# Residual adds shared between the Vector engine and GpSimd, and a finer hand-over of the last FFN output tiles into the norm

A Trainium2 kernel in raw Bass, reviewed for correctness before it was run.

## The reference

~~~python
import math
import jax, jax.numpy as jnp
from jax import lax
import numpy as np
D_MODEL = 2048
BATCH = 1
SEQ = 256
DEPTH = 1
DEC_BATCH = 1
DEC_SEQ = 256
PAST_LEN = 128
HEAD_DIM = 128
NA_HEADS = 8
GQA_Q_HEADS = 8
GQA_KV_HEADS = 2
GRID_W = 64
NA_ROWS_MAX = 8
NA_COLS = 16
NA_QCOL_BLOCK = 16
NA_KCOL_BLOCK = NA_QCOL_BLOCK + NA_COLS
Q_BLOCK = 128
ROPE_THETA = 10000.0
PLE_DIM = 256
D_FF = -(-8 * D_MODEL // (3 * 256)) * 256
RMS_EPS = 1e-6
NEG_INF = -1e30
NA_WIDTH = NA_HEADS * HEAD_DIM
GQA_Q_WIDTH = GQA_Q_HEADS * HEAD_DIM
GQA_KV_WIDTH = GQA_KV_HEADS * HEAD_DIM
IN_COLS = 3 * NA_WIDTH + GQA_Q_WIDTH + 2 * GQA_KV_WIDTH + 2 * D_MODEL
kernel_name = "hybrid_natten_gqa_sandwich_encoder"
def rmsnorm(x, g):
    xf = x.astype(jnp.float32)
    y = xf * lax.rsqrt(jnp.mean(xf * xf, axis=-1, keepdims=True) + RMS_EPS)
    return (y * g.astype(jnp.float32)).astype(x.dtype)
def neighbourhood_attention(q, k, v, rpb):
    B, S, H, Dh = q.shape
    rows = S // GRID_W
    kh = min(NA_ROWS_MAX, rows)
    n_cb = GRID_W // NA_QCOL_BLOCK
    scale = 1.0 / math.sqrt(Dh)
    qc = np.arange(GRID_W).reshape(n_cb, NA_QCOL_BLOCK)
    cs = np.clip(qc - NA_COLS // 2, 0, GRID_W - NA_COLS)
    kc0 = np.clip(np.arange(n_cb) * NA_QCOL_BLOCK - NA_COLS // 2, 0, GRID_W - NA_KCOL_BLOCK)
    kc = kc0[:, None] + np.arange(NA_KCOL_BLOCK)
    col_ok = (kc[:, None, :] >= cs[..., None]) & (kc[:, None, :] < cs[..., None] + NA_COLS)
    dc_idx = np.clip(kc[:, None, :] - qc[..., None], -(NA_COLS - 1), NA_COLS - 1) + NA_COLS - 1
    col_bias = rpb.astype(jnp.float32)[:, :, dc_idx]
    col_ok = jnp.asarray(col_ok)[None, None, :, :, None, :]
    qg = q.reshape(B, rows, n_cb, NA_QCOL_BLOCK, H, Dh)
    kg = k.reshape(B, rows, GRID_W, H, Dh)[:, :, kc]
    vg = v.reshape(B, rows, GRID_W, H, Dh)[:, :, kc]
    def row_step(r):
        rs = jnp.clip(r - kh // 2, 0, rows - kh)
        q_r = lax.dynamic_index_in_dim(qg, r, axis=1, keepdims=False)
        k_r = lax.dynamic_slice_in_dim(kg, rs, kh, axis=1)
        v_r = lax.dynamic_slice_in_dim(vg, rs, kh, axis=1)
        s = jnp.einsum('bjqhd,bijkhd->bhjqik', q_r, k_r,
                       preferred_element_type=jnp.float32) * scale
        dr_idx = rs + jnp.arange(kh) - r + NA_ROWS_MAX - 1
        bias = jnp.take(col_bias, dr_idx, axis=1).transpose(0, 2, 3, 1, 4)
        s = jnp.where(col_ok, s + bias[None], NEG_INF)
        pr = jax.nn.softmax(s, axis=(-2, -1))
        return jnp.einsum('bhjqik,bijkhd->bjqhd', pr.astype(v.dtype), v_r)
    out = lax.map(row_step, jnp.arange(rows))
    return out.transpose(1, 0, 2, 3, 4, 5).reshape(B, S, H * Dh)
def axial_rope(x):
    S = x.shape[1]
    t = jnp.arange(S)
    half = x.shape[-1] // 2
    inv_freq = ROPE_THETA ** (-jnp.arange(0, half, 2, dtype=jnp.float32) / half)
    xf = x.astype(jnp.float32)
    def rot(xs, pos):
        ang = pos.astype(jnp.float32)[:, None] * inv_freq[None, :]
        cos = jnp.concatenate([jnp.cos(ang), jnp.cos(ang)], axis=-1)[None, :, None, :]
        sin = jnp.concatenate([jnp.sin(ang), jnp.sin(ang)], axis=-1)[None, :, None, :]
        x1, x2 = jnp.split(xs, 2, axis=-1)
        return xs * cos + jnp.concatenate([-x2, x1], axis=-1) * sin
    y = jnp.concatenate([rot(xf[..., :half], t // GRID_W), rot(xf[..., half:], t % GRID_W)], axis=-1)
    return y.astype(x.dtype)
def gqa_attention(q, k, v):
    B, S, Hq, Dh = q.shape
    Hkv = k.shape[2]
    G = Hq // Hkv
    nb = S // Q_BLOCK
    scale = 1.0 / math.sqrt(Dh)
    qb = q.reshape(B, nb, Q_BLOCK, Hkv, G, Dh).transpose(1, 0, 2, 3, 4, 5)
    def block(q_blk):
        s = jnp.einsum('bqhgd,bkhd->bhgqk', q_blk, k, preferred_element_type=jnp.float32) * scale
        pr = jax.nn.softmax(s, axis=-1)
        return jnp.einsum('bhgqk,bkhd->bqhgd', pr.astype(v.dtype), v)
    o = lax.map(block, qb)
    return o.transpose(1, 0, 2, 3, 4, 5).reshape(B, S, Hq * Dh)
def encoder_layer(h, p_l, g_pre_mix, w_in, rpb, g_q, g_k, w_branch_a, w_branch_b, w_out,
                  g_post_mix, g_pre_ffn, w_ffn_in, w_ffn_out, g_post_ffn, w_ple, w_ple_gate, g_ple):
    B, S, _ = h.shape
    xn = rmsnorm(h, g_pre_mix)
    proj = xn @ w_in
    offs = np.cumsum([NA_WIDTH, NA_WIDTH, NA_WIDTH, GQA_Q_WIDTH, GQA_KV_WIDTH, GQA_KV_WIDTH, D_MODEL])
    qa, ka, va, qb, kb, vb, gate_a, gate_b = jnp.split(proj, offs, axis=-1)
    qa = qa.reshape(B, S, NA_HEADS, HEAD_DIM)
    ka = ka.reshape(B, S, NA_HEADS, HEAD_DIM)
    va = va.reshape(B, S, NA_HEADS, HEAD_DIM)
    qb = axial_rope(rmsnorm(qb.reshape(B, S, GQA_Q_HEADS, HEAD_DIM), g_q))
    kb = axial_rope(rmsnorm(kb.reshape(B, S, GQA_KV_HEADS, HEAD_DIM), g_k))
    vb = vb.reshape(B, S, GQA_KV_HEADS, HEAD_DIM)
    ya = neighbourhood_attention(qa, ka, va, rpb) @ w_branch_a
    yb = gqa_attention(qb, kb, vb) @ w_branch_b
    mix = (jax.nn.sigmoid(gate_a) * ya + jax.nn.sigmoid(gate_b) * yb) @ w_out
    h = h + rmsnorm(mix, g_post_mix)
    gu = rmsnorm(h, g_pre_ffn) @ w_ffn_in
    g, u = jnp.split(gu, 2, axis=-1)
    h = h + rmsnorm((jax.nn.silu(g) * u) @ w_ffn_out, g_post_ffn)
    e = p_l @ w_ple
    h = h + rmsnorm(jax.nn.sigmoid(h @ w_ple_gate) * e, g_ple)
    return h
def setup_inputs(seed: int = 0) -> dict:
    key = jax.random.key(seed)
    ks = jax.random.split(key, 24)
    f32 = jnp.float32
    def w(k, shape, fan_in):
        return jax.random.normal(k, shape, f32) * fan_in ** -0.5
    def gain(k, shape):
        return 1.0 + 0.1 * jax.random.normal(k, shape, f32)
    return {
        "x_prompt": jax.random.normal(ks[0], (BATCH, SEQ, D_MODEL), f32),
        "x_sample": jax.random.normal(ks[1], (DEC_BATCH, DEC_SEQ, D_MODEL), f32),
        "p_prompt": jax.random.normal(ks[2], (DEPTH, BATCH, SEQ, PLE_DIM), f32),
        "p_sample": jax.random.normal(ks[3], (DEPTH, DEC_BATCH, DEC_SEQ, PLE_DIM), f32),
        "g_pre_mix": gain(ks[4], (DEPTH, D_MODEL)),
        "w_in": w(ks[5], (DEPTH, D_MODEL, IN_COLS), D_MODEL),
        "rpb": 0.1 * jax.random.normal(ks[6], (DEPTH, NA_HEADS, 2 * NA_ROWS_MAX - 1, 2 * NA_COLS - 1), f32),
        "g_q": gain(ks[7], (DEPTH, HEAD_DIM)),
        "g_k": gain(ks[8], (DEPTH, HEAD_DIM)),
        "w_branch_a": w(ks[9], (DEPTH, NA_WIDTH, D_MODEL), NA_WIDTH),
        "w_branch_b": w(ks[10], (DEPTH, GQA_Q_WIDTH, D_MODEL), GQA_Q_WIDTH),
        "w_out": w(ks[11], (DEPTH, D_MODEL, D_MODEL), D_MODEL),
        "g_post_mix": gain(ks[12], (DEPTH, D_MODEL)),
        "g_pre_ffn": gain(ks[13], (DEPTH, D_MODEL)),
        "w_ffn_in": w(ks[14], (DEPTH, D_MODEL, 2 * D_FF), D_MODEL),
        "w_ffn_out": w(ks[15], (DEPTH, D_FF, D_MODEL), D_FF),
        "g_post_ffn": gain(ks[16], (DEPTH, D_MODEL)),
        "w_ple": w(ks[17], (DEPTH, PLE_DIM, D_MODEL), PLE_DIM),
        "w_ple_gate": w(ks[18], (DEPTH, D_MODEL, D_MODEL), D_MODEL),
        "g_ple": gain(ks[19], (DEPTH, D_MODEL)),
    }
def reference(x_prompt, x_sample, p_prompt, p_sample, g_pre_mix, w_in, rpb, g_q, g_k,
              w_branch_a, w_branch_b, w_out, g_post_mix, g_pre_ffn, w_ffn_in, w_ffn_out,
              g_post_ffn, w_ple, w_ple_gate, g_ple):
    h_p = x_prompt
    h_s = x_sample
    for i in range(DEPTH):
        lw = (g_pre_mix[i], w_in[i], rpb[i], g_q[i], g_k[i], w_branch_a[i], w_branch_b[i], w_out[i],
              g_post_mix[i], g_pre_ffn[i], w_ffn_in[i], w_ffn_out[i], g_post_ffn[i],
              w_ple[i], w_ple_gate[i], g_ple[i])
        h_p = encoder_layer(h_p, p_prompt[i], *lw)
        h_s = encoder_layer(h_s, p_sample[i], *lw)
    y_prompt = h_p
    y_sample = h_s
    return (y_prompt, y_sample)
_drawn_inputs = setup_inputs
def setup_inputs(seed=0):
    import zlib
    import numpy as np
    out = dict(_drawn_inputs(seed))
    spreads = {}
    factors = {}
    for name, (base, spread) in spreads.items():
        noise = np.random.default_rng([zlib.crc32(name.encode()), seed]).standard_normal(out[name].shape)
        drawn = base * np.exp(spread * noise) if base else spread * noise
        out[name] = __import__('jax').numpy.asarray(drawn.astype(out[name].dtype))
    for name, factor in factors.items():
        out[name] = (out[name] * factor).astype(out[name].dtype)
    return out
~~~

## The kernel before

This version passed the check below.

Parts that the change does not touch are left out, as marked.

~~~python
from contextlib import ExitStack
import numpy as np
import concourse.bass as bass
from concourse import mybir
F32 = mybir.dt.float32
F32R = mybir.dt.float32r
ALU = mybir.AluOpType
ACT = mybir.ActivationFunctionType
AX_X = mybir.AxisListType.X
P = 128
T = 512
GROUPS = 2
S = T // GROUPS
TT = T // P
D = 2048
KT = D // P
DH = 128
HEADS = 8
KV = 2
PER_KV = HEADS // KV
GRID = 64
NA_COLS = 16
NA_ROWS_MAX = 8
DF = 5632
FT = DF // P
CH = 4
CHUNKS = FT // CH
PLE = 256
EPS = 1e-6
SCALE = DH ** -0.5
NEG = -1e30
HALF = 8
PADC = 128
E_ROWS = 6
C_QA, C_KA, C_VA = 0, HEADS * DH, 2 * HEADS * DH
C_QB = 3 * HEADS * DH
C_KB = C_QB + HEADS * DH
C_VB = C_KB + KV * DH
C_GA = C_VB + KV * DH
C_GB = C_GA + D
HEAD_UNITS = 8
GROUP_UNITS = 2 + PER_KV * HEAD_UNITS
N_BRANCH = KV * GROUP_UNITS
N_OUT = N_BRANCH + KT
N_EMBED_A = N_OUT + KT
N_FFN = N_EMBED_A + 1
IN_UNITS, OUT_UNITS = 2 * CH, KT // 4
CHUNK_UNITS = IN_UNITS + OUT_UNITS
N_EMBED_B = N_FFN + CHUNKS * CHUNK_UNITS
N_PLE = N_EMBED_B + 1
N_END = N_PLE + KT
NORM_MIX = 1 + KV * (1 + PER_KV)
NORM_FFN_IN = NORM_MIX + 1
NORM_FFN = NORM_MIX + 2
NORM_PLE = NORM_MIX + 3
G_PRE, G_POST, G_FFN, G_PFFN, G_PLE = range(5)
B_SCORE, B_PT, B_NORM, B_MISC = 2, 4, 6, 7
IN_BANKS = (4, 5, 6, 7, 0, 1, 2, 3)
OUT_BANKS = (4, 0, 4, 0)
EMBED_A_BANKS = ((2, 3, 7, 0), (1, 2, 3, 7))
EMBED_B_BANKS = ((4, 5, 6, 7), (1, 2, 3, 4))
SCALED_BY_DVE = (0,)
Y_BY_POOL = (1, 4, 7, 10, 13)
Y_BY_DVE = tuple(k for k in range(KT) if k not in Y_BY_POOL)
SCALED_BY_POOL = tuple(k for k in range(KT) if k not in SCALED_BY_DVE)
B_H_NORM = 3
PLE_BANKS = (6, 7)
LAG = 5
X_SQ_BY_ACT = 12
X_PARTS = ((0, 1), (1, 4), (4, 8), (8, 12), (12, 16))
BIAS_PARTS = HEADS * E_ROWS * GRID // T
def shape_constants():
    half = DH // 2
    inv = (np.float32(10000.0) ** (-np.arange(0, half, 2, dtype=np.float32) / np.float32(half))).astype(np.float32)
    t = np.arange(T) % S
    ang = np.zeros((P, T), np.float32)
    for d in range(DH):
        pos = (t // GRID if d < half else t % GRID).astype(np.float32)
# ... lines 79 to 95 left out
def build(nc, xT, pT, gains, gains_qk, w_in, rpb, w_branch_a, w_branch_b, w_out, w_ffn_in, w_ffn_out,
          w_ple, w_ple_gate, rope_cos, rope_sin, rope_rot, flip, col_mask, ident, yT):
    ctx = ExitStack()
    with ctx:
        KB = 1024
        R_X = 16512
        R_Q = R_X + 64 * KB
        R_O = R_Q + 64 * KB
        R_W = R_O + 32 * KB
        R_S = R_W + 40 * KB
# ... lines 106 to 173 left out
        var = at("var", tiny + 64, [P, TT])
        rs = at("rs", tiny + 96, [P, TT])
        top = at("top", tiny + 128, [P, 2, TT])
        neg_top = at("neg_top", tiny + 160, [P, 2, TT])
        psum_p = at("psum_p", tiny + 192, [P, 2, TT])
        inv_p = at("inv_p", tiny + 224, [P, 2, TT])
        bank = ctx.enter_context(nc.psum_tensor("bank", [P, 8, T], F32))
        gate_dram = nc.dram_tensor("gate_dram", [KT, 2, P, T], F32, kind="Internal")
        embed_dram = nc.dram_tensor("embed_dram", [8, P, T], F32, kind="Internal")
        pad_dram = nc.dram_tensor("pad_dram", [HEADS * (2 * NA_ROWS_MAX - 1), PADC], F32, kind="Internal")
        def sem(name):
            return ctx.enter_context(nc.semaphore(name))
        raw_landed = [sem("raw_landed0"), sem("raw_landed1")]
        hi_ready = sem("hi_ready")
        lo_ready = sem("lo_ready")
        unit_done = sem("unit_done")
        unit_read = sem("unit_read")
        x_landed = [sem(f"x_landed{i}") for i in range(5)]
        const_landed = sem("const_landed")
        mask_landed = sem("mask_landed")
        ident_landed = sem("ident_landed")
        gains_landed = sem("gains_landed")
        ones_set = sem("ones_set")
        warmed = sem("warmed")
        pad_set = sem("pad_set")
# ... lines 199 to 261 left out
        mixed = sem("mixed")
        mix_hi_ready = sem("mix_hi_ready")
        mix_lo_ready = sem("mix_lo_ready")
        resid_landed = sem("resid_landed")
        p_landed = sem("p_landed")
        p_hi_ready = sem("p_hi_ready")
        p_lo_ready = sem("p_lo_ready")
        sq_ready = sem("sq_ready")
        sq_added = sem("sq_added")
        gained = sem("gained")
        scaled_v = sem("scaled_v")
        scaled_p = sem("scaled_p")
        resid_ready = sem("resid_ready")
        resid_hi_ready = sem("resid_hi_ready")
        resid_lo_ready = sem("resid_lo_ready")
        h_sq_ready = sem("h_sq_ready")
        h_sq_added = sem("h_sq_added")
        embed_half = sem("embed_half")
        embed_read = sem("embed_read")
        embed_stored = sem("embed_stored")
        embed_landed = sem("embed_landed")
        sums_zero = sem("sums_zero")
        silu_ready = sem("silu_ready")
        hid_ready = sem("hid_ready")
        hid_hi_ready = sem("hid_hi_ready")
        hid_lo_ready = sem("hid_lo_ready")
        ple_sig = sem("ple_sig")
        ple_ready = sem("ple_ready")
        y_scaled_v = sem("y_scaled_v")
        y_scaled_p = sem("y_scaled_p")
        y_ready_v = sem("y_ready_v")
        y_ready_p = sem("y_ready_p")
        y_stored = sem("y_stored")
        w_in_v = w_in.rearrange("(k p) n -> p k n", p=P)
        wa_v = w_branch_a.rearrange("(k p) n -> p k n", p=P)
        wb_v = w_branch_b.rearrange("(k p) n -> p k n", p=P)
        wo_v = w_out.rearrange("(k p) n -> p k n", p=P)
        wi_v = w_ffn_in.rearrange("(k p) n -> p k n", p=P)
        wf_v = w_ffn_out.rearrange("(k p) n -> p k n", p=P)
# ... lines 301 to 307 left out
        def _(sp):
            def fetch(n, half, src, shape=None):
                sp.wait_ge(lo_ready, 2 * n + half + 1)
                dst = w_raw[:, half] if shape is None else w_raw[:, half].rearrange("p s c -> p (s c)").rearrange(
                    "p (k c) -> p k c", k=shape)
                sp.dma_start(dst, src).then_inc(raw_landed[half], 16)
            def fetch_tall(n, view, col):
                for half in range(2):
                    fetch(n, half, view[:, half * HALF:(half + 1) * HALF, bass.ds(col, P)])
            for i, (first, end) in enumerate(X_PARTS):
                sp.dma_start(x_f[:, first:end], x_v[:, first:end]).then_inc(x_landed[i], 16)
                if i == 0:
                    fetch_tall(0, w_in_v, C_KB)
            sp.dma_start(ident_t[:], ident).then_inc(ident_landed, 16)
            sp.dma_start(mask_t[:], col_mask).then_inc(mask_landed, 16)
            sp.dma_start(flip_t[:], flip).then_inc(mask_landed, 16)
            sp.dma_start(cos_t[:], rope_cos).then_inc(const_landed, 16)
            sp.dma_start(sin_t[:], rope_sin).then_inc(const_landed, 16)
            sp.dma_start(rot_f[:], rope_rot).then_inc(const_landed, 16)
            for j in range(KV):
                n0 = j * GROUP_UNITS
# ... lines 329 to 345 left out
            for slot in range(2):
                sp.wait_ge(gate_stored[slot], 16 * KT)
            sp.wait_ge(head_lo_ready, KT)
            for slot in range(2):
                sp.dma_start(gate_in[:, slot], gate_dram.ap()[slot].rearrange("g p t -> p g t")).then_inc(
                    gate_landed[slot], 16)
            with sp.Fori(1, KT // 2) as i:
                for slot in range(2):
                    n = i * 2 + (N_BRANCH + slot)
                    fetch(n, 0, wa_v[:, :, bass.ds(i * 2 * P + slot * P, P)])
                    fetch(n, 1, wb_v[:, :, bass.ds(i * 2 * P + slot * P, P)])
                    sp.wait_ge(unit_read, n)
                    sp.dma_start(gate_in[:, slot], gate_dram.ap()[bass.ds(i * 2 + slot, 1)].rearrange(
                        "m g p t -> p (m g) t")).then_inc(gate_landed[slot], 16)
            for m in range(2):
                fetch_tall(N_OUT + m, wo_v, m * P)
            sp.wait_ge(mix_lo_ready, KT)
            sp.dma_start(p_f[:], p_v).then_inc(p_landed, 16)
            sp.dma_start(resid[:, 0:2], x_v[:, 0:2]).then_inc(resid_landed, 16)
            with sp.Fori(1, KT // 2) as i:
                for m in range(2):
                    fetch_tall(i * 2 + (N_OUT + m), wo_v, i * 2 * P + m * P)
                sp.dma_start(resid[:, bass.ds(i * 2, 2)], x_v[:, bass.ds(i * 2, 2)]).then_inc(resid_landed, 16)
            def fetch_embed(n, first):
                for half in range(2):
# ... lines 371 to 377 left out
                    for half in range(2):
                        fetch(n + u, half, wf_v[:, bass.ds(f + 2 * half, 2), u * 4 * P:(u + 1) * 4 * P], 2)
            fetch_embed(N_EMBED_A, 0)
            fetch_in(N_FFN, 0)
            with sp.Fori(1, CHUNKS) as c:
                n = c * CHUNK_UNITS + (N_FFN - OUT_UNITS)
                fetch_out(n, c * CH - CH)
                fetch_in(n + OUT_UNITS, c * CH)
            fetch_out(N_EMBED_B - OUT_UNITS, FT - CH)
            fetch_embed(N_EMBED_B, 8)
            for m in range(2):
                fetch_tall(N_PLE + m, wg_v, m * P)
            sp.wait_ge(resid_ready, KT + 8)
            sp.dma_start(sums[:, 0:8], embed_dram.ap().rearrange("m p t -> p m t")).then_inc(embed_landed, 16)
            with sp.Fori(1, KT // 2) as i:
                for m in range(2):
                    fetch_tall(i * 2 + (N_PLE + m), wg_v, i * 2 * P + m * P)
            for k in range(KT):
                if k in Y_BY_POOL:
                    sp.wait_ge(y_ready_p, Y_BY_POOL.index(k) + 1)
                else:
                    sp.wait_ge(y_ready_v, Y_BY_DVE.index(k) + 1)
                sp.dma_start(y_v[:, k], resid[:, k]).then_inc(y_stored, 16)
            sp.wait_ge(y_stored, 16 * KT)
        @block.gpsimd
        def _(pool):
            def root(q):
                pool.wait_ge(norm_var, q + 1)
                nc.gpsimd.tensor_tensor(rs[:], var[:], minus_half[:], ALU.pow).then_inc(norm_root, 1)
            nc.gpsimd.memset(rpb_pad[:], 0.0).then_inc(pad_set, 1)
            nc.gpsimd.memset(ones[:], 1.0).then_inc(ones_set, 1)
            nc.gpsimd.memset(minus_half[:], -0.5).then_inc(ones_set, 1)
            for k in range(X_SQ_BY_ACT):
                for i, (first, _) in enumerate(X_PARTS):
                    if k == first:
                        pool.wait_ge(x_landed[i], 16)
                nc.gpsimd.tensor_tensor(x_sq[:, k], x_f[:, k], x_f[:, k], ALU.mult).then_inc(x_sq_p, 1)
            pool.wait_ge(ones_set, 2)
            root(0)
            nc.gpsimd.memset(sq_sum[:], 0.0).then_inc(sq_added, 1)
            with pool.Fori(1, NORM_MIX) as q:
                root(q)
            root(NORM_MIX)
            def scale(which):
                pool.wait_ge(rstd_ready, 2 + 2 * which)
                for k in SCALED_BY_POOL:
                    pool.wait_ge(gained, which * KT + k + 1)
                    nc.gpsimd.tensor_tensor(sums[:, k], sums[:, k], rstd[:], ALU.mult).then_inc(scaled_p, 1)
            scale(0)
            root(NORM_FFN_IN)
            pool.wait_ge(resid_ready, KT)
            nc.gpsimd.memset(sums[:], 0.0).then_inc(sums_zero, 1)
            nc.gpsimd.memset(sq_sum[:], 0.0).then_inc(sq_added, 1)
            root(NORM_FFN)
            nc.gpsimd.memset(sq_sum[:], 0.0).then_inc(sq_added, 1)
            scale(1)
            root(NORM_PLE)
            pool.wait_ge(rstd_ready, 5)
            for i, k in enumerate(Y_BY_POOL):
                pool.wait_ge(gained, 2 * KT + k + 1)
                nc.gpsimd.tensor_tensor(sums[:, k], sums[:, k], rstd[:], ALU.mult).then_inc(y_scaled_p, 1)
                pool.wait_ge(y_scaled_p, i + 1)
                nc.gpsimd.tensor_tensor(resid[:, k], resid[:, k], sums[:, k], ALU.add).then_inc(y_ready_p, 1)
        @block.scalar
        def _(act):
            def split_hi(n, par, half, free=True):
                act.wait_ge(raw_landed[half], 16 * n + 16)
                nc.scalar.copy(w_hi[:, 2 * par + half], w_raw[:, half]).then_inc(hi_ready, 1)
            def next_hi(n, par):
                act.wait_ge(unit_done, n + 1)
                for half in range(2):
# ... lines 449 to 457 left out
            def x_hi(k):
# ... lines 459 to 461 left out
                nc.scalar.activation(act_hi[:, k], x_f[:, k], ACT.Identity,
                                     scale=g_t[:, G_PRE, k:k + 1]).then_inc(x_hi_ready, 1)
            split_hi(0, 0, 0)
            for k in range(KT):
# ... lines 466 to 484 left out
            def head_norm_inputs(n, g):
                act.wait_ge(unit_read, n + 2)
                nc.scalar.activation(qk_sq[:], qk_raw[:], ACT.Square).then_inc(qk_sq_ready, 1)
                nc.scalar.activation(qk_hi[:], qk_raw[:], ACT.Identity,
                                     scale=gqk_t[:, g:g + 1]).then_inc(qk_hi_ready, 1)
            def rope_high(e, dst):
                act.wait_ge(rope_done, e + 1)
                nc.scalar.copy(dst[:], rope_c[:]).then_inc(rope_hi_ready, 1)
            def na_high(n, dst):
                act.wait_ge(unit_read, n + 2)
                nc.scalar.copy(dst[:], qkv_f[:]).then_inc(na_hi_ready, 1)
            def exps(ready, value, src, which, scale, done):
                act.wait_ge(ready, value)
                for t in range(TT):
# ... lines 499 to 565 left out
            def give_gain(count, tile, gain):
                act.wait_ge(sq_ready, count + 1)
                nc.scalar.activation(tile, tile, ACT.Identity, scale=gain).then_inc(gained, 1)
            def square_and_gain(count, slot, starts, tile, gain):
                square(count, slot, starts, tile)
                give_gain(count, tile, gain)
            def out_tile(n, m, par):
                act.wait_ge(unit_read, n + 2)
                square_and_gain(m, par, 1, sums[:, bass.ds(m, 1)], g_t[:, G_POST, bass.ds(m, 1)])
                next_hi(n, par)
            with act.Fori(0, KT // 2 - 1) as i:
                for m in range(2):
                    out_tile(i * 2 + (N_OUT + m), i * 2 + m, m)
            act.wait_ge(p_landed, 16)
            nc.scalar.copy(p_hi[:], p_f[:]).then_inc(p_hi_ready, 1)
            for m in range(KT - 2, KT):
                out_tile(N_OUT + m, m, m % 2)
            def embed_part(first, count, banks):
                for i in range(count):
                    nc.scalar.copy(embed[:, first + i], bank[:, banks[i]]).then_inc(embed_read, 1)
            act.wait_ge(embed_half, 1)
            embed_part(0, 4, EMBED_A_BANKS[0])
            for k in range(KT):
                act.wait_ge(resid_ready, k + 1)
                nc.scalar.activation(act_hi[:, k], resid[:, k], ACT.Identity,
                                     scale=g_t[:, G_FFN, k:k + 1]).then_inc(resid_hi_ready, 1)
                nc.scalar.activation(sums[:, k], resid[:, k], ACT.Square).then_inc(h_sq_ready, 1)
                if k == 3:
                    act.wait_ge(unit_done, N_EMBED_A + 1)
                    split_hi(N_EMBED_A + 2, 0, 0)
                if k == 6:
                    split_hi(N_EMBED_A + 2, 0, 1)
            embed_part(4, 4, EMBED_A_BANKS[1])
            act.wait_ge(embed_read, 8)
            act.dma_start(embed_dram.ap().rearrange("m p t -> p m t"), embed[:]).then_inc(embed_stored, 16)
            def ffn_in(n, f, first=False):
                for i in range(CH):
# ... lines 603 to 605 left out
                    if ahead:
                        act.wait_ge(unit_done, n + 2)
                        split_hi(n + 3, 1 - par, 0)
                        split_hi(n + 3, 1 - par, 1)
                    act.wait_ge(unit_read, n + 2 * i + 1)
                    nc.scalar.activation(tmp[:, 0], tmp[:, 0], ACT.Silu).then_inc(silu_ready, 1)
                    if not ahead:
# ... lines 613 to 618 left out
                    if not ahead:
                        split_hi(n + 2 * i + 3, 1 - par, 1)
            def ffn_out(n):
                for u in range(OUT_UNITS):
                    next_hi(n + u, (N_FFN + u) % 2)
            ffn_in(N_FFN, 0, True)
            with act.Fori(1, CHUNKS) as c:
                n = c * CHUNK_UNITS + (N_FFN - OUT_UNITS)
                ffn_out(n)
                ffn_in(n + OUT_UNITS, c * CH)
            for u in range(OUT_UNITS):
                n = N_EMBED_B - OUT_UNITS + u
                next_hi(n, n % 2)
                act.wait_ge(unit_read, n + 1)
                for k in range(4 * u, 4 * u + 4):
                    square(KT + k, k % 2, 1, sums[:, k:k + 1])
                for k in range(4 * u, 4 * u + 4):
                    give_gain(KT + k, sums[:, k:k + 1], g_t[:, G_PFFN, k:k + 1])
            act.wait_ge(embed_half, 2)
            embed_part(0, 4, EMBED_B_BANKS[0])
            for k in range(KT):
                act.wait_ge(resid_ready, KT + k + 1)
                nc.scalar.copy(act_hi[:, k], resid[:, k]).then_inc(resid_hi_ready, 1)
                if k == 3:
                    act.wait_ge(unit_done, N_EMBED_B + 1)
                    split_hi(N_EMBED_B + 2, (N_EMBED_B + 2) % 2, 0)
                if k == 6:
                    split_hi(N_EMBED_B + 2, (N_EMBED_B + 2) % 2, 1)
            embed_part(4, 4, EMBED_B_BANKS[1])
            def ple_tile(n, m, par, slot, more=True):
                act.wait_ge(unit_done, n + 1)
                nc.scalar.activation(tmp[:, 0], bank[:, PLE_BANKS[slot]], ACT.Sigmoid).then_inc(ple_sig, 1)
                if more:
                    next_hi(n, par)
# ... lines 653 to 660 left out
        def _(dve):
            def split_lo(n, par, half):
                dve.wait_ge(hi_ready, 2 * n + half + 1)
                nc.vector.tensor_tensor(w_lo[:, 2 * par + half], w_raw[:, half],
                                        w_hi[:, 2 * par + half].bitcast(F32), ALU.subtract).then_inc(lo_ready, 1)
            def next_lo(n, par):
                for half in range(2):
                    split_lo(n + 2, par, half)
            def mean_square(q, width, src_bank):
                dve.wait_ge(norm_summed, q + 1)
                nc.vector.tensor_scalar(var[:], bank[:, src_bank, 0:TT], 1.0 / width, EPS, ALU.mult,
                                        ALU.add).then_inc(norm_var, 1)
            def diagonal(q, first=False):
                dve.wait_ge(norm_root, q + 1)
# ... lines 675 to 678 left out
            def evacuate(n, par, dst):
                dve.wait_ge(unit_done, n + 1)
                nc.vector.tensor_tensor(dst, bank[:, par], rstd[:], ALU.mult).then_inc(unit_read, 1)
            nc.vector.memset(top[:], 0.0).then_inc(lo_ready, 1)
            nc.vector.memset(neg_top[:], 0.0).then_inc(lo_ready, 1)
            nc.vector.memset(inv_p[:], 0.0).then_inc(unit_read, 1)
            dve.wait_ge(gains_landed, 32)
            def x_lo(k):
# ... lines 687 to 696 left out
            dve.wait_ge(x_sq_p, 8)
            nc.vector.tensor_tensor(x_sq[:, 0:4], x_sq[:, 0:4], x_sq[:, 4:8], ALU.add).then_inc(x_sq_added, 1)
            dve.wait_ge(x_sq_p, 12)
            dve.wait_ge(x_sq_added, 1)
            nc.vector.tensor_tensor(x_sq[:, 0:4], x_sq[:, 0:4], x_sq[:, 8:12], ALU.add).then_inc(x_sq_added, 1)
            dve.wait_ge(x_sq_s, 4)
            dve.wait_ge(x_sq_added, 2)
            nc.vector.tensor_tensor(x_sq[:, 0:4], x_sq[:, 0:4], x_sq_last[:], ALU.add).then_inc(x_sq_added, 1)
            dve.wait_ge(x_sq_added, 3)
            nc.vector.tensor_tensor(x_sq[:, 0:2], x_sq[:, 0:2], x_sq[:, 2:4], ALU.add).then_inc(x_sq_added, 1)
            dve.wait_ge(x_sq_added, 4)
            nc.vector.tensor_tensor(sq_sum[:], x_sq[:, 0], x_sq[:, 1], ALU.add).then_inc(x_sq_added, 1)
            split_lo(2, 0, 0)
            def bias_parts(first, end):
# ... lines 711 to 848 left out
            with dve.Fori(0, KT // 2) as i:
                for slot in range(2):
# ... lines 851 to 854 left out
                    nc.vector.tensor_tensor(mix_a[:], bank[:, 2 * slot], gate_in[:, slot, 0], ALU.mult)
                    nc.vector.tensor_tensor(mix_b[:], bank[:, 2 * slot + 1], gate_in[:, slot, 1], ALU.mult).then_inc(unit_read, 1)
                    dve.wait_ge(unit_read, n + 2)
                    nc.vector.tensor_tensor(mix_a[:], mix_a[:], mix_b[:], ALU.add).then_inc(mixed, 1)
                    next_lo(n, slot)
                    dve.wait_ge(mix_hi_ready, m + 1)
                    nc.vector.tensor_tensor(act_lo[:, bass.ds(m, 1)], mix_a[:].rearrange("p (a t) -> p a t", a=1),
                                            act_hi[:, bass.ds(m, 1)].bitcast(F32), ALU.subtract).then_inc(mix_lo_ready, 1)
                    dve.wait_ge(mix_lo_ready, m + 1)
            def add_square(count, slot, starts):
                dve.wait_ge(sq_ready, count + 1)
                dve.wait_ge(sq_added, count + starts)
                nc.vector.tensor_tensor(sq_sum[:], sq_sum[:], sq[:, slot], ALU.add).then_inc(sq_added, 1)
            def out_tile(n, m, par, more=True):
                dve.wait_ge(unit_done, n + 1)
                nc.vector.tensor_copy(sums[:, bass.ds(m, 1)], bank[:, par:par + 1]).then_inc(unit_read, 1)
                if more:
                    next_lo(n, par)
# ... lines 873 to 884 left out
            def residual(which, norm, norm_bank, gain_out, filler):
# ... lines 886 to 889 left out
                keep_rstd(norm, norm_bank, 2 + 2 * which)
                def scale(k):
                    dve.wait_ge(gained, which * KT + k + 1)
                    nc.vector.tensor_tensor(sums[:, k], sums[:, k], rstd[:], ALU.mult).then_inc(scaled_v, 1)
                def low(k):
                    dve.wait_ge(resid_hi_ready, which * KT + k + 1)
                    if gain_out is None:
                        nc.vector.tensor_tensor(act_lo[:, k], resid[:, k], act_hi[:, k].bitcast(F32),
                                                ALU.subtract).then_inc(resid_lo_ready, 1)
                    else:
                        nc.vector.scalar_tensor_tensor(act_lo[:, k], resid[:, k], g_t[:, gain_out, k:k + 1],
                                                       act_hi[:, k].bitcast(F32), ALU.mult,
                                                       ALU.subtract).then_inc(resid_lo_ready, 1)
                scale(SCALED_BY_DVE[0])
                for k in range(KT):
                    if k in SCALED_BY_DVE:
                        dve.wait_ge(scaled_v, which * len(SCALED_BY_DVE) + SCALED_BY_DVE.index(k) + 1)
                    else:
                        dve.wait_ge(scaled_p, which * len(SCALED_BY_POOL) + SCALED_BY_POOL.index(k) + 1)
                    nc.vector.tensor_tensor(resid[:, k], resid[:, k], sums[:, k], ALU.add).then_inc(resid_ready, 1)
                    if k + 1 in SCALED_BY_DVE:
                        scale(k + 1)
                    if k:
                        low(k - 1)
                    if k == 2:
                        split_lo(filler + 1, par, 1)
                    if k == 4:
                        split_lo(filler + 2, 1 - par, 0)
                    if k == 9:
                        split_lo(filler + 2, 1 - par, 1)
                low(KT - 1)
            dve.wait_ge(resid_landed, 16 * KT // 2)
            residual(0, NORM_MIX, B_NORM, G_FFN, N_EMBED_A)
            dve.wait_ge(h_sq_ready, KT)
            for i in range(1, 4):
                if i == 2:
                    next_lo(N_FFN, N_FFN % 2)
                if i > 1:
                    dve.wait_ge(h_sq_added, i - 1)
                nc.vector.tensor_tensor(sums[:, 0:4], sums[:, 0:4], sums[:, 4 * i:4 * i + 4], ALU.add).then_inc(h_sq_added, 1)
            dve.wait_ge(h_sq_added, 3)
            nc.vector.tensor_tensor(sums[:, 0:2], sums[:, 0:2], sums[:, 2:4], ALU.add).then_inc(h_sq_added, 1)
            dve.wait_ge(h_sq_added, 4)
            nc.vector.tensor_tensor(sq_sum[:], sums[:, 0], sums[:, 1], ALU.add).then_inc(h_sq_added, 1)
            next_lo(N_FFN + 1, (N_FFN + 1) % 2)
            mean_square(NORM_FFN_IN, D, B_H_NORM)
            diagonal(NORM_FFN_IN)
            keep_rstd(NORM_FFN_IN, B_H_NORM, 3)
            def ffn_in(n, f, first=False):
                for i in range(CH):
# ... lines 940 to 942 left out
                    dve.wait_ge(unit_done, n + 2 * i + 1)
                    nc.vector.tensor_tensor(tmp[:, 0], bank[:, b], rstd[:], ALU.mult).then_inc(unit_read, 1)
                    if not ahead:
                        next_lo(n + 2 * i, par)
                    dve.wait_ge(unit_done, n + 2 * i + 2)
                    nc.vector.tensor_tensor(tmp[:, 1], bank[:, IN_BANKS[2 * i + 1]], rstd[:], ALU.mult).then_inc(unit_read, 1)
                    dve.wait_ge(silu_ready, f + i + 1)
                    dve.wait_ge(unit_read, n + 2 * i + 2)
                    if not ahead:
                        dve.wait_ge(hid_lo_ready, f + i)
                    nc.vector.tensor_tensor(sq[:, 0], tmp[:, 0], tmp[:, 1], ALU.mult).then_inc(hid_ready, 1)
                    if not ahead:
                        split_lo(n + 2 * i + 3, 1 - par, 0)
                    dve.wait_ge(hid_hi_ready, f + i + 1)
                    nc.vector.tensor_tensor(hid_lo[:, i], sq[:, 0], hid_hi[:, i].bitcast(F32),
                                            ALU.subtract).then_inc(hid_lo_ready, 1)
                    if not ahead:
                        split_lo(n + 2 * i + 3, 1 - par, 1)
            def ffn_out(n, last):
                for u in range(OUT_UNITS):
                    dve.wait_ge(unit_done, n + u + 1)
                    for i in range(4):
                        m = 4 * u + i
                        ins = nc.vector.tensor_tensor(sums[:, m], sums[:, m], bank[:, OUT_BANKS[u] + i], ALU.add)
                    ins.then_inc(unit_read, 1)
                    if last:
                        if u < OUT_UNITS - 1:
                            next_lo(n + u, (n + u) % 2)
                        for i in range(4):
                            add_square(KT + 4 * u + i, (4 * u + i) % 2, 2)
                    else:
                        next_lo(n + u, (N_FFN + u) % 2)
            ffn_in(N_FFN, 0, True)
            dve.wait_ge(sums_zero, 1)
            with dve.Fori(1, CHUNKS) as c:
                n = c * CHUNK_UNITS + (N_FFN - OUT_UNITS)
                ffn_out(n, False)
                ffn_in(n + OUT_UNITS, c * CH)
            ffn_out(N_EMBED_B - OUT_UNITS, True)
            residual(1, NORM_FFN, 0, None, N_EMBED_B)
            dve.wait_ge(embed_landed, 16)
            dve.wait_ge(embed_read, 16)
            def ple_tile(n, m, par, slot, emb, more=True):
                dve.wait_ge(ple_sig, m + 1)
                nc.vector.tensor_tensor(sums[:, bass.ds(m, 1)], tmp[:, 0:1], emb, ALU.mult).then_inc(ple_ready, 1)
                if more:
                    next_lo(n, par)
# ... lines 990 to 1002 left out
            for i, k in enumerate(Y_BY_DVE + (None,)):
                if k is not None:
                    dve.wait_ge(gained, 2 * KT + k + 1)
                    nc.vector.tensor_tensor(sums[:, k], sums[:, k], rstd[:], ALU.mult).then_inc(y_scaled_v, 1)
                if i:
                    done = Y_BY_DVE[i - 1]
                    dve.wait_ge(y_scaled_v, i)
                    nc.vector.tensor_tensor(resid[:, done], resid[:, done], sums[:, done], ALU.add).then_inc(y_ready_v, 1)
        @block.tensor
        def _(pe):
            def unit(n, par, terms, fillers=0, gate=None, hooks=None, free=True,
                     half_sem=None):
                if free:
                    pe.wait_ge(unit_read, n - fillers)
                for idx, (b, hi, lo, start, stop) in enumerate(terms):
                    half, sub = divmod(idx, HALF)
# ... lines 1019 to 1028 left out
                    if half_sem is not None and idx == HALF - 1:
                        last.then_inc(half_sem, 1)
                last.then_inc(unit_done, 1)
            def tall(b):
                return [(b, act_hi[:, k], act_lo[:, k], k == 0, k == KT - 1) for k in range(KT)]
            def sum_tokens(src, b):
                for t in range(TT):
                    last = nc.tensor.matmul(bank[:, b, t:t + 1], src[:, t * P:(t + 1) * P], ones[:, 0:1],
                                            start=True, stop=True)
                last.then_inc(norm_summed, 1)
            def spread(q, b):
                pe.wait_ge(norm_diag, q + 1)
# ... lines 1041 to 1164 left out
            with pe.Fori(1, KT // 2) as i:
                for m in range(2):
                    unit(i * 2 + (N_OUT + m), m, tall(m))
            def embed_unit(n, banks, squares, norm, b, sum_at, spread_at, taken):
                terms = [(banks[half][m], p_hi[:, k], p_lo[:, k], k == 0, k == 1)
                         for half in range(2) for k in range(2) for m in range(4)]
# ... lines 1171 to 1173 left out
                def gate(idx):
                    if HALF <= idx < HALF + 4 and banks[1][idx - HALF] in banks[0]:
                        pe.wait_ge(embed_read, taken + banks[0].index(banks[1][idx - HALF]) + 1)
                unit(n, n % 2, terms, hooks={sum_at: sums_hook, spread_at: lambda: spread(norm, b)}, gate=gate,
                     free=False, half_sem=embed_half)
            pe.wait_ge(p_lo_ready, 1)
            pe.wait_ge(unit_read, N_EMBED_A)
            embed_unit(N_EMBED_A, EMBED_A_BANKS, KT + 1, NORM_MIX, B_NORM, 4, HALF, 0)
            def pair(n, banks, ready):
                for k in range(KT + LAG):
                    for u, idx in ((0, k), (1, k - LAG)):
# ... lines 1185 to 1197 left out
                        if idx == KT - 1:
                            last.then_inc(unit_done, 1)
            pair(N_FFN, IN_BANKS, 0)
            pe.wait_ge(embed_read, 8)
# ... lines 1202 to 1207 left out
            unit(N_FFN + 4, (N_FFN + 4) % 2, tall(IN_BANKS[4]), free=False)
            pe.wait_ge(unit_read, N_FFN + 1)
            for i in range(5, IN_UNITS):
                unit(N_FFN + i, (N_FFN + i) % 2, tall(IN_BANKS[i]), free=False)
# ... lines 1212 to 1216 left out
                    terms = [(OUT_BANKS[u] + m, hid_hi[:, k], hid_lo[:, k], k == 0, k == CH - 1)
                             for k in range(CH) for m in range(4)]
                    def gate(idx):
                        if idx % 4 == 0:
                            pe.wait_ge(hid_lo_ready, f + (idx // 4 + 1))
                    unit(n + u, (N_FFN + u) % 2, terms, fillers=1, gate=gate if u == 0 else None)
            with pe.Fori(1, CHUNKS) as c:
                n = c * CHUNK_UNITS + (N_FFN - OUT_UNITS)
                ffn_out(n, c * CH - CH)
                ffn_in(n + OUT_UNITS)
            ffn_out(N_EMBED_B - OUT_UNITS, FT - CH)
            pe.wait_ge(unit_read, N_EMBED_B - 1)
            embed_unit(N_EMBED_B, EMBED_B_BANKS, 2 * KT + 2, NORM_FFN, 0, HALF, 12, 8)
            pe.wait_ge(embed_read, 12)
            pair(N_PLE, PLE_BANKS, KT)
            with pe.Fori(1, KT // 2) as i:
                for m in range(2):
                    pe.wait_ge(ple_sig, i * 2 + (m - 1))
                    unit(i * 2 + (N_PLE + m), (N_PLE + m) % 2, tall(PLE_BANKS[m]), free=False)
            for i, (ready, value, src) in enumerate(((sq_added, 3 * KT + 1, sq_sum[:]),
                                                     (sq_ready, 3 * KT - 1, sq[:, 0]),
                                                     (sq_ready, 3 * KT, sq[:, 1]))):
                pe.wait_ge(ready, value)
                for t in range(TT):
                    last = nc.tensor.matmul(bank[:, 0, t:t + 1], src[:, t * P:(t + 1) * P], ones[:, 0:1],
                                            start=i == 0 and t == 0, stop=i == 2, skip_group_check=True)
            last.then_inc(norm_summed, 1)
            spread(NORM_PLE, 0)
def kernel(x_prompt, x_sample, p_prompt, p_sample, g_pre_mix, w_in, rpb, g_q, g_k, w_branch_a, w_branch_b,
# ... lines 1246 to 1269 left out
    aps = {name: nc.dram_tensor(name, a.shape, mybir.dt.from_np(a.dtype), kind="ExternalInput").ap()
           for name, a in feeds.items()}
    aps["yT"] = nc.dram_tensor("yT", (D, T), F32, kind="ExternalOutput").ap()
# ... lines 1273 to 1276 left out
~~~

## The change

The change shortens the serial stretch around the two residual norms. GpSimd, which already scales most `sums` tiles, also adds tiles 14 and 15 into `resid`. The ready count is split into one semaphore per producing engine, with `wait_resid` choosing between them. In the last FFN output unit each tile is handed to ScalarE as soon as it is summed, so squaring overlaps the remaining adds. The weight split moves behind those squares, and the norm's spread matmul is issued one term earlier.

~~~diff
--- before.py
+++ after.py
@@ -62,8 +62,10 @@
 SCALED_BY_DVE = (0,)
 Y_BY_POOL = (1, 4, 7, 10, 13)
 Y_BY_DVE = tuple(k for k in range(KT) if k not in Y_BY_POOL)
 SCALED_BY_POOL = tuple(k for k in range(KT) if k not in SCALED_BY_DVE)
+ADDED_BY_DVE = 14
+ADDED_BY_POOL = KT - ADDED_BY_DVE
 B_H_NORM = 3
 PLE_BANKS = (6, 7)
 LAG = 5
 X_SQ_BY_ACT = 12
@@ -182,8 +184,13 @@
         embed_dram = nc.dram_tensor("embed_dram", [8, P, T], F32, kind="Internal")
         pad_dram = nc.dram_tensor("pad_dram", [HEADS * (2 * NA_ROWS_MAX - 1), PADC], F32, kind="Internal")
         def sem(name):
             return ctx.enter_context(nc.semaphore(name))
+        def wait_resid(engine, which, k):
+            if k < ADDED_BY_DVE:
+                engine.wait_ge(resid_ready_v, which * ADDED_BY_DVE + k + 1)
+            else:
+                engine.wait_ge(resid_ready_p, which * ADDED_BY_POOL + k - ADDED_BY_DVE + 1)
         raw_landed = [sem("raw_landed0"), sem("raw_landed1")]
         hi_ready = sem("hi_ready")
         lo_ready = sem("lo_ready")
         unit_done = sem("unit_done")
@@ -270,9 +277,10 @@
         sq_added = sem("sq_added")
         gained = sem("gained")
         scaled_v = sem("scaled_v")
         scaled_p = sem("scaled_p")
-        resid_ready = sem("resid_ready")
+        resid_ready_v = sem("resid_ready_v")
+        resid_ready_p = sem("resid_ready_p")
         resid_hi_ready = sem("resid_hi_ready")
         resid_lo_ready = sem("resid_lo_ready")
         h_sq_ready = sem("h_sq_ready")
         h_sq_added = sem("h_sq_added")
@@ -284,8 +292,9 @@
         silu_ready = sem("silu_ready")
         hid_ready = sem("hid_ready")
         hid_hi_ready = sem("hid_hi_ready")
         hid_lo_ready = sem("hid_lo_ready")
+        last_sums = sem("last_sums")
         ple_sig = sem("ple_sig")
         ple_ready = sem("ple_ready")
         y_scaled_v = sem("y_scaled_v")
         y_scaled_p = sem("y_scaled_p")
@@ -386,9 +395,9 @@
             fetch_out(N_EMBED_B - OUT_UNITS, FT - CH)
             fetch_embed(N_EMBED_B, 8)
             for m in range(2):
                 fetch_tall(N_PLE + m, wg_v, m * P)
-            sp.wait_ge(resid_ready, KT + 8)
+            wait_resid(sp, 1, 7)
             sp.dma_start(sums[:, 0:8], embed_dram.ap().rearrange("m p t -> p m t")).then_inc(embed_landed, 16)
             with sp.Fori(1, KT // 2) as i:
                 for m in range(2):
                     fetch_tall(i * 2 + (N_PLE + m), wg_v, i * 2 * P + m * P)
@@ -422,11 +431,14 @@
                 pool.wait_ge(rstd_ready, 2 + 2 * which)
                 for k in SCALED_BY_POOL:
                     pool.wait_ge(gained, which * KT + k + 1)
                     nc.gpsimd.tensor_tensor(sums[:, k], sums[:, k], rstd[:], ALU.mult).then_inc(scaled_p, 1)
+                    if k >= ADDED_BY_DVE:
+                        pool.wait_ge(scaled_p, which * len(SCALED_BY_POOL) + SCALED_BY_POOL.index(k) + 1)
+                        nc.gpsimd.tensor_tensor(resid[:, k], resid[:, k], sums[:, k], ALU.add).then_inc(resid_ready_p, 1)
+            pool.wait_ge(resid_landed, 16 * KT // 2)
             scale(0)
             root(NORM_FFN_IN)
-            pool.wait_ge(resid_ready, KT)
             nc.gpsimd.memset(sums[:], 0.0).then_inc(sums_zero, 1)
             nc.gpsimd.memset(sq_sum[:], 0.0).then_inc(sq_added, 1)
             root(NORM_FFN)
             nc.gpsimd.memset(sq_sum[:], 0.0).then_inc(sq_added, 1)
@@ -585,9 +597,9 @@
                     nc.scalar.copy(embed[:, first + i], bank[:, banks[i]]).then_inc(embed_read, 1)
             act.wait_ge(embed_half, 1)
             embed_part(0, 4, EMBED_A_BANKS[0])
             for k in range(KT):
-                act.wait_ge(resid_ready, k + 1)
+                wait_resid(act, 0, k)
                 nc.scalar.activation(act_hi[:, k], resid[:, k], ACT.Identity,
                                      scale=g_t[:, G_FFN, k:k + 1]).then_inc(resid_hi_ready, 1)
                 nc.scalar.activation(sums[:, k], resid[:, k], ACT.Square).then_inc(h_sq_ready, 1)
                 if k == 3:
@@ -627,18 +639,26 @@
                 ffn_out(n)
                 ffn_in(n + OUT_UNITS, c * CH)
             for u in range(OUT_UNITS):
                 n = N_EMBED_B - OUT_UNITS + u
-                next_hi(n, n % 2)
-                act.wait_ge(unit_read, n + 1)
+                if u < OUT_UNITS - 1:
+                    next_hi(n, n % 2)
+                    act.wait_ge(unit_read, n + 1)
                 for k in range(4 * u, 4 * u + 4):
+                    if u == OUT_UNITS - 1:
+                        if k < KT - 1:
+                            act.wait_ge(last_sums, k - 4 * u + 1)
+                        else:
+                            act.wait_ge(unit_read, n + 1)
                     square(KT + k, k % 2, 1, sums[:, k:k + 1])
+                if u == OUT_UNITS - 1:
+                    next_hi(n, n % 2)
                 for k in range(4 * u, 4 * u + 4):
                     give_gain(KT + k, sums[:, k:k + 1], g_t[:, G_PFFN, k:k + 1])
             act.wait_ge(embed_half, 2)
             embed_part(0, 4, EMBED_B_BANKS[0])
             for k in range(KT):
-                act.wait_ge(resid_ready, KT + k + 1)
+                wait_resid(act, 1, k)
                 nc.scalar.copy(act_hi[:, k], resid[:, k]).then_inc(resid_hi_ready, 1)
                 if k == 3:
                     act.wait_ge(unit_done, N_EMBED_B + 1)
                     split_hi(N_EMBED_B + 2, (N_EMBED_B + 2) % 2, 0)
@@ -901,15 +921,14 @@
                                                        act_hi[:, k].bitcast(F32), ALU.mult,
                                                        ALU.subtract).then_inc(resid_lo_ready, 1)
                 scale(SCALED_BY_DVE[0])
                 for k in range(KT):
-                    if k in SCALED_BY_DVE:
-                        dve.wait_ge(scaled_v, which * len(SCALED_BY_DVE) + SCALED_BY_DVE.index(k) + 1)
-                    else:
-                        dve.wait_ge(scaled_p, which * len(SCALED_BY_POOL) + SCALED_BY_POOL.index(k) + 1)
-                    nc.vector.tensor_tensor(resid[:, k], resid[:, k], sums[:, k], ALU.add).then_inc(resid_ready, 1)
-                    if k + 1 in SCALED_BY_DVE:
-                        scale(k + 1)
+                    if k < ADDED_BY_DVE:
+                        if k in SCALED_BY_DVE:
+                            dve.wait_ge(scaled_v, which * len(SCALED_BY_DVE) + SCALED_BY_DVE.index(k) + 1)
+                        else:
+                            dve.wait_ge(scaled_p, which * len(SCALED_BY_POOL) + SCALED_BY_POOL.index(k) + 1)
+                        nc.vector.tensor_tensor(resid[:, k], resid[:, k], sums[:, k], ALU.add).then_inc(resid_ready_v, 1)
                     if k:
                         low(k - 1)
                     if k == 2:
                         split_lo(filler + 1, par, 1)
@@ -960,15 +979,23 @@
                         split_lo(n + 2 * i + 3, 1 - par, 1)
             def ffn_out(n, last):
                 for u in range(OUT_UNITS):
                     dve.wait_ge(unit_done, n + u + 1)
+                    if last and u == OUT_UNITS - 1:
+                        for i in range(4):
+                            m = 4 * u + i
+                            nc.vector.tensor_tensor(sums[:, m], sums[:, m], bank[:, OUT_BANKS[u] + i],
+                                                    ALU.add).then_inc(last_sums if i < 3 else unit_read, 1)
+                            if i:
+                                add_square(KT + m - 1, (m - 1) % 2, 2)
+                        add_square(KT + m, m % 2, 2)
+                        continue
                     for i in range(4):
                         m = 4 * u + i
                         ins = nc.vector.tensor_tensor(sums[:, m], sums[:, m], bank[:, OUT_BANKS[u] + i], ALU.add)
                     ins.then_inc(unit_read, 1)
                     if last:
-                        if u < OUT_UNITS - 1:
-                            next_lo(n + u, (n + u) % 2)
+                        next_lo(n + u, (n + u) % 2)
                         for i in range(4):
                             add_square(KT + 4 * u + i, (4 * u + i) % 2, 2)
                     else:
                         next_lo(n + u, (N_FFN + u) % 2)
@@ -1225,9 +1252,9 @@
                 ffn_out(n, c * CH - CH)
                 ffn_in(n + OUT_UNITS)
             ffn_out(N_EMBED_B - OUT_UNITS, FT - CH)
             pe.wait_ge(unit_read, N_EMBED_B - 1)
-            embed_unit(N_EMBED_B, EMBED_B_BANKS, 2 * KT + 2, NORM_FFN, 0, HALF, 12, 8)
+            embed_unit(N_EMBED_B, EMBED_B_BANKS, 2 * KT + 2, NORM_FFN, 0, HALF, 11, 8)
             pe.wait_ge(embed_read, 12)
             pair(N_PLE, PLE_BANKS, KT)
             with pe.Fori(1, KT // 2) as i:
                 for m in range(2):
~~~

## The check

The check is the build for the chip, then a run in the instruction-level simulator with its race detector on. The run must end, and the outputs must be finite and agree with the reference within bounds. The ways it can end:

A. it passes
B. a data race: two accesses to the same memory (SBUF, PSUM or DRAM) that nothing orders, a PSUM bank conflict among them
C. a semaphore race: a wait that different increments can meet, or an increment or clear that is not ordered with a wait and can change what the wait sees
D. deadlock or hang: instructions wait on each other for ever, whether the build finds the cycle, the simulator stops, or the run times out
E. NaN or inf turns up in an output or on the way
F. wrong values: finite, but they differ from the reference by more than the check allows
G. a read of memory that was never written or still holds another tile's data, or an access out of bounds
H. the build refuses the kernel: no space, an operand or instruction that the hardware rules do not allow, or a check of the builder such as low-precision accumulation
I. the chip stops the program with an error

## The review, before the run

**Residual counts.** `ADDED_BY_DVE` is 14 and `ADDED_BY_POOL` is 2.
- DVE raises `resid_ready_v` 14 times per residual and Pool raises `resid_ready_p` twice.
- `wait_resid` asks for `which * 14 + k + 1` or `which * 2 + k - 13`, so the totals are 14/28 and 2/4.
- Each semaphore has one incrementing engine, so no wait can be met by a different increment.
- SP's `wait_resid(sp, 1, 7)` is 22, which means adds 0 to 7 of the second residual. Those are the last reads of `sums[:, 0:8]` before the embed DMA overwrites them.

**Pool's own chain.** `SCALED_BY_POOL` is 1..15, so tile k has index k-1. The new wait is `scaled_p >= which * 15 + k`, exactly the multiply just issued, so Pool's read of `sums[:, k]` follows its write.

**`resid[:, 14:16]`.**
- In the first residual, Pool waits for `resid_landed` at 16 * 16 // 2 = 128. The eight DMAs (one plus seven loop trips) add 16 each, so only the full total meets it. The wait sits after `root(NORM_MIX)`, so it does not block that root.
- DVE's `low(14)` and `low(15)` read Pool's result through `resid_ready_p`, then ACT, then `resid_hi_ready`.
- In the second residual, Pool overwrites these tiles only after `rstd_ready` 4. That comes after DVE's earlier `low` reads and after ACT's reads, which DVE observed through `resid_hi_ready` and `h_sq_ready`.
- The final y adds on DVE for 14 and 15 come after `low(15)`.

**The dropped `pool.wait_ge(resid_ready, KT)` before `memset(sums)`.** `root(NORM_FFN_IN)` waits for `norm_var`. That follows PE's token sum, the `h_sq_added` chain and `dve.wait_ge(h_sq_ready, KT)`. ACT squares tile k only after `wait_resid(act, 0, k)`. Every reader and writer of `sums` is therefore already behind that root, and the dropped wait was redundant.

**Last FFN unit: the place that deserves the least trust.** `sq_added` stands at 18 when the second norm starts (1 + 16 + 1).
- `add_square(KT + k, .., 2)` needs 18 + k.
- ACT's `square` body is hidden. To protect a two-slot `sq`, it must wait for add k-2, which is `sq_added` at 17 + k.
- DVE runs sums12, sums13, add12, sums14, add13, sums15, add14, add15.
- ACT runs square12 after `last_sums` 1, needing add10. It runs square13 after 2, needing add11. It runs square14 after 3, needing add12, which DVE issues before sums14. It runs square15 after `unit_read`, needing add13, which DVE issues before sums15.
- No cycle exists. `unit_read` still rises once for the unit, and ACT's final wait is `n + 1` = `N_EMBED_B`, as before.

**`next_hi` after the squares.** It splits unit `N_EMBED_B + 1`. DVE first needs those halves in `residual(1)`, after all the adds. SP's fetch for that unit depends on `lo_ready` of unit `N_EMBED_B`, produced by `next_lo` at u = 2. The order of `hi_ready` increments is unchanged.

**PSUM.** The last unit uses banks 0 to 3, while the embed unit's first half writes banks 4 to 7, free after `unit_read` reaches `N_EMBED_B - 1`. The sum hook at term 8 is passed `2 * KT + 2` = 34 for `sq_added`, so all sixteen adds, and hence the reads of banks 0 to 3, are finished before banks 1 to 3 are rewritten.

**Spread at term 11.** It writes bank 0 while groups are open in banks 1, 2 and 3. By the Trainium skill's "PSUM — Partial Sum Buffer", a starting matmul clears only its own bank, so those groups survive. `norm_diag` needs PE's sums from term 8, Pool's root and DVE. Any weight split DVE does first needs only ACT's `next_hi`, which precedes ACT's embed waits. The term-11 gate needs `embed_read` 9, which follows `embed_half` at term 7. Neither waits on a later PE instruction.

**Numerics and legality.** The same fp32 adds run in the same order per tile. Pool touches only SBUF, and its in-place `resid` add has the form already used for y. Three semaphores replace one. The removed `scale(k + 1)` branch was dead, since `SCALED_BY_DVE` is `(0,)`.

Chances: A 89%, B 4%, C 1%, D 3%, E 0.5%, F 1%, G 0.5%, H 0.7%, I 0.3%.

Forecast: A.

## The result

The version passed the check.

## Why

No earlier try and no run with a part left out is shown. The evidence is the passing run plus the printed lines, and the explanation below is reasoned from those lines.

**Residual counts.** Each ready semaphore now has one raising engine. DVE raises `resid_ready_v` 14 times per residual and Pool raises `resid_ready_p` twice. `wait_resid` asks for `which * ADDED_BY_DVE + k + 1` or `which * ADDED_BY_POOL + k - ADDED_BY_DVE + 1`. For tile 15 of the second residual that is 2 + 15 - 14 + 1 = 4, the final total. If both engines had raised one shared count, a wait for tile k could have been met by the other engine's increment (not run).

**Pool's multiply and add.** The add reads `sums[:, k]` after `pool.wait_ge(scaled_p, which * len(SCALED_BY_POOL) + SCALED_BY_POOL.index(k) + 1)`. The index of tile k is k - 1, so the wait names the multiply just issued.

**Landing of `resid`.** Pool waits for 128, which all eight DMAs must supply. In code order DVE's own `resid_landed` wait also precedes `keep_rstd(norm, norm_bank, 2 + 2 * which)` in `residual(0, ...)`. `scale(0)` starts behind `rstd_ready` 2, so Pool's explicit wait looks like a second cover. The body of `keep_rstd` is left out.

**Reuse of `sums[:, 14:16]`.** Pool now reads these tiles where DVE did before.
- In the first residual, ACT's `Square` overwrites tile k only after `wait_resid(act, 0, k)`.
- Pool's later `memset(sums[:], 0.0)` follows `root(NORM_FFN_IN)`. DVE supplies that root's `norm_var` after `dve.wait_ge(h_sq_ready, KT)`, so the dropped wait was covered.
- In the second residual, DVE's `ple_tile` rewrites tiles 14 and 15 after `low(14)` and `low(15)`. Those waited on `resid_hi_ready`, which ACT raised after Pool's adds.

**Last FFN unit.** `sq_added` is 18 before the sixteen adds of the last chunk's four output units and 34 after them. In code order DVE issues the sums of tiles 12 and 13, add 12, sums 14, add 13, sums 15, add 14 and add 15. ACT's squares of 12, 13 and 14 wait for `last_sums` 1, 2 and 3. The square of 15 waits for `unit_read`, which this unit still raises once. With two `sq` slots, square 14 needs add 12 and square 15 needs add 13. DVE issues each of these adds before the sum that the square waits for, so there is no cycle.

**The moved split.** ACT's `next_hi` now follows square 15. DVE's `continue` means the last unit asks for no low half. Had DVE split unit `N_EMBED_B + 1` before the sum of tile 15, it would have waited for a `hi_ready` that ACT raises only after square 15. Square 15 waits for that same DVE sum, so this would deadlock (not run).

**PSUM.** The sums hook at term 8 is passed 34 for `sq_added`, so, if the hook runs ahead of that term's matmul, every sum that reads banks 0 to 3 has finished before the embed unit writes them again. The spread at term 11 writes bank 0 while groups are open in banks 1 to 3. The Trainium skill's "PSUM — Partial Sum Buffer" says a starting matmul clears bits only in its own bank, so those partial sums survive.

**What is not settled.** The bodies of `square`, `residual`'s opening lines, the sums hook and the order of hook and gate inside `unit` are left out. The pass is consistent with the roles assumed for them, but it does not show which single wait carries each ordering. It also does not show whether the change saves time.

## On a chip

The pass says nothing of speed: by the Trainium skill's "SBUF — State Buffer", a DVE instruction with two SBUF inputs and a GpSimd instruction that reads SBUF block each other on a shared port, so adds split between the two may overlap less than the code suggests. Whether the chip's GpSimd and Vector adds round alike for these fp32 tiles rests on nothing shown.

## The review in hindsight

The forecast of A was right. The deciding step was to write out DVE's order in the last unit, "sums12, sums13, add12, sums14, add13, sums15, add14, add15", and set each ACT square against it. That showed every add a square needs being issued before the sum the square waits for. The count of 34 for `sq_added` then closed the reuse of banks 1 to 3.

The review marked the hidden body of `square` as an assumption and derived its wait from the two `sq` slots, which was the careful way to treat it.

One dependency was not written out. In the second residual Pool became the last reader of `sums[:, 14:16]`, and DVE's `ple_tile` later overwrites those tiles. The review followed `resid[:, 14:16]` to the y adds but did not follow `sums` to that write. What closes it is ACT's `wait_resid(act, 1, k)` followed by `dve.wait_ge(resid_hi_ready, which * KT + k + 1)` in `low`, a chain the review had already named for another purpose.

## What to carry to other kernels

When work on some tiles moves to another engine, list every later writer of each operand as well as every reader of the result. Give each producing engine its own count and recompute every wait from that engine's share per pass. When a batch hand-over is cut into single tiles, write both engines' instruction orders side by side and check that each wait names something the other engine issues without first needing an instruction that the waiter issues after that wait.
